# Transformer layer with two gated FFNs, latent and differential attention

A Trainium2 kernel in Tile, and a series of changes to it. Each change is traced through the code, then its result is given.

The kernel runs a gated FFN, a mixer with latent and differential attention plus four gated branches, and a second gated FFN, each closed by a layer norm. Every fp32 operand of the projections is split into a high and a low part by `split`, and pairs of 512-column projections are formed from seven block products (`seven`) and ordinary ones (`plain`) that accumulate in PSUM banks named by `PLACES`. A `Plan` lists these units as items; loads and splits run ahead of the issued unit, `behind` holds calls that lag, and `at` and `later` place side work at given items or steps. Almost all large tiles share the tag `act` with `SLOTS = 41` slots, among them the weight ring, the input forms, the snapshots and the residual rows. The order of the calls in the code fixes who reads which write, and the tile framework derives the semaphores from it.

## The inputs

The reference program's inputs, by name, type and shape:

~~~text
x: float32 [1, 256, 2048]
positions: int32 [1, 256]
ln1_g: float32 [1, 2048]
ln1_b: float32 [1, 2048]
ffn1_w_gate: float32 [1, 2048, 5632]
ffn1_w_up: float32 [1, 2048, 5632]
ffn1_w_down: float32 [1, 5632, 2048]
w_in: float32 [1, 2048, 8256]
mla_q_norm_g: float32 [1, 512]
mla_w_uq: float32 [1, 512, 1536]
mla_kv_norm_g: float32 [1, 512]
mla_w_uk: float32 [1, 512, 1024]
mla_w_uv: float32 [1, 512, 1024]
diff_lambda_q1: float32 [1, 128]
diff_lambda_k1: float32 [1, 128]
diff_lambda_q2: float32 [1, 128]
diff_lambda_k2: float32 [1, 128]
diff_subln_g: float32 [1, 256]
w_branch_mla: float32 [1, 1024, 2048]
w_branch_diff: float32 [1, 1024, 2048]
w_out: float32 [1, 2048, 2048]
ln2_g: float32 [1, 2048]
ln2_b: float32 [1, 2048]
ffn2_w_gate: float32 [1, 2048, 5632]
ffn2_w_up: float32 [1, 2048, 5632]
ffn2_w_down: float32 [1, 5632, 2048]
ln3_g: float32 [1, 2048]
ln3_b: float32 [1, 2048]
~~~

## The kernel

This version passes the check below. Parts that the changes do not touch are left out, as marked.

~~~python
import heapq
import math
from collections import deque
from contextlib import ExitStack
import concourse.bass as bass
import concourse.tile as tile
from concourse import mybir
from concourse.masks import make_identity
from concourse._compat import with_exitstack
F32 = mybir.dt.float32
F32R = mybir.dt.float32r
I32 = mybir.dt.int32
AF = mybir.ActivationFunctionType
ALU = mybir.AluOpType
AX = mybir.AxisListType
P = 128
T = 256
D = 2048
DFF = 5632
KD = D // P
KF = DFF // P
RANK = 512
ROPE = 64
HALF = ROPE // 2
MH = 8
DH = 4
DV = 256
G = 2
SLOTS = 41
LAG = 7
RING = 10
PRIOR = 300
WARM = 16
ALPHA = 2.0 ** 0.25
LN_EPS = 1e-5
RMS_EPS = 1e-6
LAMBDA_INIT = 0.8 - 0.6 * math.exp(-0.0)
MLA_SCALE = 192 ** -0.5
DIFF_SCALE = 128 ** -0.5
SLOPES = [2.0 ** (-2.0 * (h + 1)) for h in range(DH)]
NEG = -3.0e38
MAGIC = 12582912.0
INV_2PI = 0.15915494309189535
HALF_PI = math.pi / 2.0
PI_LO = 3.1415925
# ... lines 46 to 54 left out
def layer_kernel(ctx: ExitStack, tc: tile.TileContext, a: dict, out: bass.AP):
    nc = tc.nc
    V, S, GP, PE = nc.vector, nc.scalar, nc.gpsimd, nc.tensor
    const = ctx.enter_context(tc.tile_pool(name="const", bufs=1))
    wpool = ctx.enter_context(tc.tile_pool(name="wpool", bufs=1))
    apool = ctx.enter_context(tc.tile_pool(name="apool", bufs=1))
    small = ctx.enter_context(tc.tile_pool(name="small", bufs=1))
    psum = ctx.enter_context(tc.tile_pool(name="psum", bufs=1, space=bass.MemoryType.PSUM))
    uid = [0]
    def nm(s):
        uid[0] += 1
        return f"{s}_{uid[0]}"
    def act_tile(shape, dt=F32, name="act"):
        return apool.tile(shape, dt, tag="act", name=nm(name), bufs=SLOTS)
    def tmp_tile(shape, name="tmp", dt=F32):
        return small.tile(shape, dt, tag="tmp", name=nm(name), bufs=6)
    def sm(n, name="sm", dt=F32):
        return small.tile([P, n], dt, tag="sm", name=nm(name), bufs=24)
    def mm_bank(name="mm"):
        return psum.tile([P, 512], F32, tag="bank", name=nm(name), bufs=8)
    def tr_bank(name="tr"):
        return mm_bank(name)
    ident = const.tile([P, P], F32, name="ident")
    make_identity(nc, ident)
    warm = tr_bank()
    mask = const.tile([P, 384], F32, name="mask")
# ... lines 81 to 85 left out
    step = [0]
    def later(n, fn):
        uid[0] += 1
        heapq.heappush(todo, (step[0] + n, uid[0], fn))
    def tick():
        step[0] += 1
        while todo and todo[0][0] <= step[0]:
            heapq.heappop(todo)[2]()
    def flush():
        while todo:
            heapq.heappop(todo)[2]()
# ... lines 97 to 104 left out
        def raw(self, q):
            if q not in self.raws:
                self.raws[q] = act_tile([P, 2, 512], F32, self.name + "raw")
            return self.raws[q]
        def quad(self, q, b):
            if (q, b) not in self.tiles:
                self.tiles[q, b] = act_tile([P, 2, 4, P], F32R, self.name)
            t = self.tiles[q, b]
            return t[:, 0], t[:, 1]
        def put(self, q, b, src, i0=0, n=4):
            hi, lo = self.quad(q, b)
            hi, lo = hi[:, i0:i0 + n, :], lo[:, i0:i0 + n, :]
            if len(src.shape) == 4:
                hi, lo = (v.rearrange("p k (i c) -> p k i c", i=4) for v in (hi, lo))
            split(hi, lo, src)
            self.ready.update((4 * q + i0 + i, b) for i in range(n))
        def at(self, which, k, b):
            assert (k, b) in self.ready, (self.name, k, b)
            return self.tiles[k // 4, b][:, which, k % 4, :]
        def sevens(self, d, blocks=False):
            ra, rc = self.raw(2 * d), self.raw(2 * d + 1)
            at = self.forms.setdefault(d, {})
            st = {}
            def k_first(v):
                return v.rearrange("p (k i c) -> p k i c", k=4, i=4) if blocks else v
            def of_raw(r, b):
                return r[:, b, :].rearrange("p (i k c) -> p k i c", i=4, k=4) if blocks else r[:, b, :]
            def keep(p, hi, lo):
                at[p] = [v.rearrange("p (k t) -> p k t", k=4) for v in (hi, lo)]
            def sums():
                a0, a1, c0, c1 = (of_raw(r, b) for r in (ra, rc) for b in range(2))
                fa = st["a"] = act_tile([P, 2, 512], F32, "fa")
                fb = st["b"] = act_tile([P, 2, 512], F32, "fb")
                f5, f6, f7, f3 = (k_first(f[:, i, :]) for f in (fa, fb) for i in range(2))
                for out, in0, in1 in ((f5, a1, c1), (f7, a1, a0), (f6, a0, f5), (f3, c0, f6)):
                    V.tensor_tensor(out=out, in0=in0, in1=in1, op=ALU.subtract)
            def pair(src, p0, p1):
                hi, lo = (act_tile([P, 2, 512], F32R, "xs") for _ in range(2))
                if src is None and blocks:
                    for b in range(2):
                        split(k_first(hi[:, b, :]), k_first(lo[:, b, :]), of_raw(rc, b))
                else:
                    split(hi, lo, rc if src is None else src)
                for i, p in enumerate((p0, p1)):
                    keep(p, hi[:, i, :], lo[:, i, :])
            def minus():
                t = act_tile([P, 2, 512], F32R, "xs")
                n = tmp_tile([P, 512], "neg")
                S.mul(k_first(n), of_raw(ra, 0), -1.0)
                split(t[:, 0, :], t[:, 1, :], n)
                keep(1, t[:, 0, :], t[:, 1, :])
            return [minus, lambda: pair(None, 2, 4), sums, lambda: pair(st["a"], 5, 6), lambda: pair(st["b"], 7, 3)]
    def split(hi, lo, src):
        S.copy(hi, src)
        V.tensor_tensor(out=lo, in0=src, in1=hi.bitcast(F32), op=ALU.subtract)
# ... lines 160 to 162 left out
    ahead = [0, 0]
    def set_ring(n):
        while len(ring) > n:
            ring.pop(0)
        while len(ring) < n:
            ring.insert(0, [act_tile([P, 1024], F32R, "wring") for _ in range(2)])
    def catch_up(n):
        while len(behind) > n:
            behind.popleft()()
# ... lines 172 to 187 left out
    def look(n_loaded, n_prepared):
        ahead[:] = [n_loaded, n_prepared]
        advance(n_loaded, n_prepared)
# ... lines 191 to 200 left out
    def next_pair():
# ... lines 202 to 205 left out
        return pair
    def products(o, xs, pair, first, last):
        wh, wl = pair
        whole = [(x, wh[:, g, :]) for g, (xh, xl) in enumerate(xs) for x in (xh, xl)]
# ... lines 210 to 212 left out
    def project(w, x, k_tiles, width, done, k0=0, hook=None):
# ... lines 214 to 222 left out
        def one(j):
            st = {}
            def load():
                st["raw"] = wpool.tile([P, G * width], F32, tag="raw", name=nm("raw"), bufs=4)
                nc.sync.dma_start(st["raw"], w[j])
            def prep():
                pair = [t[:, :G * width] for t in next_pair()]
                split(*pair, st["raw"])
                st["pair"] = [t.rearrange("p (g n) -> p g n", g=G) for t in pair]
# ... lines 232 to 236 left out
    PLACES = {"chain": {1: "X", 6: "X", 7: "X", 5: "Z", 2: "Y", 4: "W", 3: "Z", (0, 0): "Y", (0, 1): "W",
# ... lines 238 to 242 left out
    class Plan:
        def __init__(self):
            self.items, self.before, self.attached, self.made = [], {}, {}, {}
        def at(self, i, fn, inline=False):
            assert i >= 0, i
            (self.before if inline else self.attached).setdefault(i, []).append(fn)
        def ahead_of(self, i, fn):
            self.made.setdefault(i, []).append(fn)
        def run(self):
# ... lines 252 to 257 left out
    def one_lag():
        lag[0] = 0
        catch_up(0)
        set_ring(6)
        look(3, 4)
    class Pair:
        def __init__(self, x, ws, kind, widths=(512, 512)):
            self.x, self.w, self.kind, self.widths = x, ws, kind, widths
            self.places = PLACES[kind]
            self.banks = {}
            self.blocks = {}
            self.seen = set()
            self.k0 = 0
        def bank(self, what):
            n = self.places[what]
            first = n not in self.banks
            if first:
                self.banks[n] = mm_bank()
            return self.banks[n], first
        def seven(self, d, p, then=None):
            fresh = {1: ("A", 0, 0), 2: ("E", 0, 2), 3: ("D", 1, 2)}
            src = {1: "A", 5: "A", 6: "A", 4: "A", 2: "E", 3: "D", 7: "D"}[p]
            joins = {6: "D", 4: "E"}
            adds = {1: "A", 6: "D"}
            def one(s):
                st = {}
                def load():
                    n, n0, o = fresh[p]
                    t = self.blocks[n, s] = act_tile([P, 1024], F32, "sraw")
                    nc.sync.dma_start(t, self.w[n0][4 * d + o + s])
                def prep():
                    t = self.blocks[src, s]
                    if p in joins:
                        V.tensor_tensor(out=t, in0=t, in1=self.blocks[joins[p], s], op=ALU.add)
                    pair = next_pair()
                    split(*pair, t)
                    st["pair"] = [v.rearrange("p (g n) -> p g n", g=G) for v in pair]
                    if p in adds:
                        nc.gpsimd.dma_start(self.blocks[adds[p], s], self.w[1][4 * d + s], accum_op=ALU.add)
                def now():
                    o, first = self.bank(p)
                    xh, xl = self.x.forms[d][p]
                    products(o, [(xh[:, 2 * s + g], xl[:, 2 * s + g]) for g in range(G)], st["pair"], first, s == 1)
                    if s == 1 and then is not None:
                        then()
                unit(load if p in fresh else None, prep, now)
            return [lambda s=s: one(s) for s in range(2)]
        def plain(self, n, j, then=None, apart=False):
            return [lambda: self.plain_unit(n, j, then, apart)]
        def plain_unit(self, n, j, then, apart):
            st = {}
            width = self.widths[n]
            def load():
                st["raw"] = wpool.tile([P, G * width], F32, tag="raw", name=nm("raw"), bufs=4)
                nc.sync.dma_start(st["raw"], self.w[n][j])
            def prep():
                pair = [v[:, :G * width] for v in next_pair()]
                split(*pair, st["raw"])
                st["pair"] = [v.rearrange("p (g n) -> p g n", g=G) for v in pair]
            def half(b):
                o, first = self.bank((n, b))
                ks = [self.k0 + 2 * j + g for g in range(G)]
                products(o[:, :width], [(self.x.at(0, k, b), self.x.at(1, k, b)) for k in ks], st["pair"], first, True)
                if then is not None:
                    then(b)
            if apart:
                unit(load, prep, lambda: half(0), lambda: half(1))
            else:
                unit(load, prep, lambda: (half(0), half(1)))
    def snapshots():
        ts = [act_tile([P, 2, 512], F32, "snap") for _ in range(2)]
        return [t[:, i, :] for t in ts for i in range(2)]
    ORDER = (1, 2, None, 5, None, 3, 6, None, 4, 7, None)
    EVEN = (1, None, 2, None, 3, None, 5, None, (6, 0), None, (6, 1), None, 4, None, 7)
    def weave(order, sevens, plains):
        plains = list(plains)
        sparse = len(plains) < order.count(None)
        r, seen = [], 0
        for i in order:
            if i is None:
                seen += 1
                if not sparse or seen % 2 == 0:
                    r.append(plains.pop(0))
            elif isinstance(i, int):
                r += sevens[i]
            else:
                r.append(sevens[i[0]][i[1]])
        return r + plains
    def group(x, w0, w1, done):
        pr = Pair(x, (w0, w1), "chain")
        bk = pr.banks
        end = KD // G
        st = {}
        def snap(i, n):
            def f():
                if "t" not in st:
                    st["t"] = snapshots()
                S.copy(st["t"][i], bk[n])
            return f
        def last0(b):
            done(0, b, bk["YW"[b]], st["t"][2 * b], ALU.subtract)
        def last1(b):
            if b == 0:
                done(1, 0, bk["Z"], st["t"][1], ALU.add)
            else:
                done(1, 1, bk["X"], st["t"][3], ALU.add)
        thens = {1: snap(0, "X"), 6: snap(1, "X"), 7: snap(2, "X"), 5: snap(3, "Z")}
        sevens = {p: pr.seven(0, p, thens.get(p)) for p in range(1, 8)}
        plains = [f for n, last in enumerate((last0, last1)) for j in range(4, end)
                  for f in pr.plain(n, j, last if j == end - 1 else None)]
        return weave(ORDER, sevens, plains)
    def opening(x, ws, done, widths=(512, 512)):
        pr = Pair(x, ws, "open", widths)
        end = KD // G
        def last(n):
            return lambda b: done(n, b, pr.banks[("YW", "ZV", "XQ")[n][b]])
        return [f for q in range(KD // 4) for n in range(len(ws)) for j in (2 * q, 2 * q + 1)
                for f in pr.plain(n, j, last(n) if j == end - 1 else None, True)]
    def rows_to_quad(src, b, x, q, gain=None, shift=None):
        t = tr_bank()
        for i in range(4):
            PE.transpose(t[:, i * P:(i + 1) * P], src[:, i * P:(i + 1) * P], ident)
        if gain is not None:
            full = x.raw(q)[:, b, :] if q in x.kept else tmp_tile([P, 512], "full")
            for i in range(4):
                k = 4 * q + i
# ... lines 384 to 387 left out
    def rstd(v, eps, n, between=None):
# ... lines 389 to 393 left out
        V.tensor_scalar(out=w, in0=v, scalar1=eps, scalar2=-4.0, op0=ALU.add, op1=ALU.mult)
        if between is not None:
            between()
        y = sm(n, "y")
        V.reciprocal(y, sd)
        t = sm(n, "t")
        if n == 1:
            V.scalar_tensor_tensor(out=t, in0=y, scalar=w, in1=y, op0=ALU.mult, op1=ALU.mult)
        else:
            y2 = sm(n, "y2")
            V.tensor_tensor(out=y2, in0=y, in1=y, op=ALU.mult)
# ... lines 405 to 407 left out
        return f
    def halves(residual, prior, gap, got, done=None, raw=False):
        rows = {}
        def row(i, h):
            t = rows[i, h] = act_tile([P, 1024], F32, "gb")
            nc.gpsimd.dma_start(t, prior[i][0:1, h * 1024:(h + 1) * 1024].partition_broadcast(P))
            later(6, lambda: S.mul(t, t, ALPHA))
        def fetch(b, h):
            t = act_tile([P, 1024], F32, "z")
            nc.gpsimd.dma_start(t, residual[b, :, h * 1024:(h + 1) * 1024])
            got(b, h, t)
            if raw:
                later(8, lambda: S.mul(t, t, ALPHA))
            if prior is None:
                return
            for i, op in ((0, ALU.mult), (1, ALU.add)):
                later(7 + i, lambda i=i, op=op: V.tensor_tensor(out=t, in0=t, in1=rows[i, h], op=op))
            if done is not None:
                later(9, lambda: done(b, h, t))
        n = 0
        for h in range(2):
            jobs = [] if prior is None else [lambda i=i, h=h: row(i, h) for i in range(2)]
            for f in jobs + [lambda b=b, h=h: fetch(b, h) for b in range(2)]:
                later(n, f)
                n += gap
    def polish(res, prior):
        def back(b, h, t):
            nc.gpsimd.dma_start(res[b, :, h * 1024:(h + 1) * 1024], t)
        halves(res, prior, 12, lambda b, h, t: None, back)
    class LayerNorm:
        def __init__(self, scale, residual, last, each, x=None, cols=None, prior=None, raw=False):
# ... lines 439 to 441 left out
            if cols is not None:
                self.cols = [small.tile([P, KD], F32, tag="cols", name=nm("cols"), bufs=4) for _ in range(2)]
# ... lines 444 to 446 left out
            self.z = [[None, None], [None, None]]
            def got(b, h, t):
                self.z[b][h] = t
            halves(residual, prior, 8 if prior is None else 3, got, raw=raw)
            self.rows = last
            self.gb = None
            self.stats = [small.tile([P, 4, 6], F32, tag="bn", name=nm("bn"), bufs=4) for _ in range(2)]
# ... lines 454 to 458 left out
        def at(self, c, b):
            return self.z[b][c // 2][:, (c % 2) * 512:(c % 2) * 512 + 512]
        def join(self, c, b, src, sign):
            z = self.at(c, b)
            V.scalar_tensor_tensor(out=z, in0=src, scalar=sign * self.scale, in1=z, op0=ALU.mult, op1=ALU.add)
        def evac(self, c, b, bank):
            z = self.at(c, b)
            with tc.high_priority(offset=PRIOR):
# ... lines 467 to 474 left out
                if c == 3:
                    self.normalise(b)
            if c == 3 and self.cols is not None:
                self.turn(b)
        def normalise(self, b):
            mv = sm(2, "mv")
            V.bn_aggr(mv, self.stats[b].rearrange("p a s -> p (a s)"))
            zs = [self.at(c, b) for c in range(4)]
            if self.cols is None:
                gs, bs = ([self.gb[i][c // 2][:, (c % 2) * 512:(c % 2) * 512 + 512] for c in range(4)] for i in range(2))
                def center(c):
                    V.scalar_tensor_tensor(out=zs[c], in0=zs[c], scalar=mv[:, 0:1], in1=gs[c],
                                           op0=ALU.subtract, op1=ALU.mult)
                r = rstd(mv[:, 1:2], LN_EPS, 1, lambda: center(0))
                for c in range(4):
# ... lines 490 to 496 left out
            for c in range(4):
                V.tensor_scalar(out=zs[c], in0=zs[c], scalar1=mv[:, 0:1], scalar2=r,
                                op0=ALU.subtract, op1=ALU.mult)
                self.each(b, c, zs[c])
        def turn(self, b):
            def one(c):
                rows_to_quad(self.at(c, b), b, self.x, c, *self.cols)
            if b == 0:
# ... lines 505 to 507 left out
                lag[0] = 0
            else:
                for c in range(4):
                    later(4 + c, lambda c=c: one(c))
                lag[0] = LAG
    def ffn(n, x, wgu, wdn, residual, rows, each, first=None, nxt=None, cols=None, prior=None):
        hb = {}
        hT = dram.tile([KF // 4, 2, P, 512], F32, name=f"hT{n}")
# ... lines 516 to 521 left out
        def half(c, b, up, gate):
# ... lines 523 to 529 left out
            if c % 2 == 1:
                later(2, lambda: put_h(b, q))
        def gu_done(c, b, bank):
            half(c, b, bank[:, 256:512], bank[:, 0:256])
        def sum_done(c, b, bank, snap, op):
            t = tmp_tile([P, 512], "gus")
            V.tensor_tensor(out=t, in0=bank, in1=snap, op=op)
            half(c, b, t[:, 256:512], t[:, 0:256])
        plan = Plan()
        items, at, ahead_of = plan.items, plan.at, plan.ahead_of
        items += opening(x, (wgu[0], wgu[1]), gu_done)
        for p in range(1, KF // 4):
            items += group(x, wgu[2 * p], wgu[2 * p + 1],
                           lambda n_, b, bank, snap, op, p=p: sum_done(2 * p + n_, b, bank, snap, op))
        for i, f in enumerate(x.sevens(0)):
            (ahead_of if first is not None else at)(i + 10, f)
        if first is not None:
            first(at, ahead_of)
        if prior is not None:
            at(KD + 22, lambda: polish(residual, prior))
        at(16, one_lag)
        hx = [Acts("h") for _ in range(2)]
        st = {}
        def get(i, q):
            nc.scalar.dma_start(hx[i].raw(q), hT[q].rearrange("b p f -> p b f"))
        def put(i, q, b):
            hx[i].put(q, b, hx[i].raw(q)[:, b, :].rearrange("p (i k c) -> p k i c", i=4, k=4))
        def take(i, q):
            at(len(items) - 16, lambda: get(i, q))
            for b in range(2):
                at(len(items) - 4 + b, lambda b=b: put(i, q, b))
        for i, (c0, c1) in enumerate(((0, 1), (2, 3))):
            pr = Pair(hx[i], (wdn[c0], wdn[c1]), "stream")
            bk = pr.banks
            sums = {}
            def gather(p, i=i, c0=c0, c1=c1, bk=bk, sums=sums):
                ln = st["ln"]
                if p == 1:
                    sums["t"] = snapshots()
                s1, s2, s3, q5 = sums["t"]
                def more(n, out, bank, src, c, b, sign):
                    def f():
                        if bank is not None:
                            V.tensor_tensor(out=out, in0=bk[bank], in1=src, op=ALU.add)
                        ln.join(c, b, out, sign)
                    later(n, f)
                if p == 1:
                    S.copy(s1, bk["U1"])
                    more(1, s1, None, None, c0, 0, -1.0)
                if p == 6:
                    V.tensor_tensor(out=s2, in0=bk["U6"], in1=s1, op=ALU.add)
                if p == 7:
                    more(1, s3, "U7", s2, c0, 1, -1.0)
                    more(3, s2, "Q", s2, c1, 0, 1.0)
                    more(5, s3, "Q", s3, c1, 1, 1.0)
            def ends(n, i=i, c0=c0, c1=c1, bk=bk):
                names = (("Y", "W"), ("Z", "V"))[n]
                return lambda b: st["ln"].evac((c0, c1)[n], b, bk[names[b]])
            def lone(q, ns=(0, 0, 1, 1), apart=False, i=i, pr=pr):
                if (q, 0) not in pr.seen:
                    pr.seen.add((q, 0))
                    take(i, q)
                js = {0: [2 * q, 2 * q + 1], 1: [2 * q, 2 * q + 1]}
                r = []
                for n in ns:
                    j = js[n].pop(0)
                    r += pr.plain(n, j, ends(n) if j == KF // G - 1 else None, apart)
                return r
            def seven(d, qs, last, i=i, pr=pr, gather=gather):
                t = len(items)
                at(t - 18, lambda: get(i, 2 * d))
                at(t - 16, lambda: get(i, 2 * d + 1))
                for k, f in enumerate(hx_forms(i, d)):
                    at(t + (-5, -3, 0, 6, 3)[k], f)
                for m, q in enumerate(qs):
                    at(t - 12 + 12 * m, lambda q=q: get(i, q))
                    for b in range(2):
                        at(t - 1 + b + 11 * m, lambda q=q, b=b: put(i, q, b))
                plains = [f for q in qs for n in range(2) for g in range(2) for f in pr.plain(n, 2 * q + g)]
                sevens = {p: pr.seven(d, p, (lambda p=p: gather(p)) if last else None) for p in range(1, 8)}
                return weave(EVEN, sevens, plains)
            def hx_forms(i, d):
                box = []
                def step(k):
                    if not box:
                        box.extend(hx[i].sevens(d, True))
                    box[k]()
                return [lambda k=k: step(k) for k in range(5)]
            if i == 0:
                at(len(items) + 2, lambda: st.update(ln=LayerNorm(0.5, residual, rows, each, nxt, cols, None, prior is None)))
            items += lone(4)
            items += seven(0, (5, 6), False)
            items += lone(7)
            if i == 0:
# ... lines 624 to 628 left out
                items += lone(10)
            else:
                items += seven(1, (8,), True)
                if rows is not None:
                    for k in range(4):
                        at(len(items) - 6 + 2 * k, lambda k=k: st["ln"].take_row(k % 2, k // 2))
# ... lines 635 to 639 left out
    def at_unit(u, fn):
        def hook(j):
            if j == u:
                fn()
        return hook
    def widen():
        look(3, 2)
        set_ring(RING)
        lag[0] = LAG
    bias = [const.tile([P, 384], F32, name=f"bias{h}") for h in range(DH)]
    sincos = const.tile([P, 2, 2, HALF], F32, name="sincos")
    lam = const.tile([P, 1], F32, name="lam")
    subg = const.tile([P, DV], F32, name="subg")
# ... lines 653 to 712 left out
    def rope(dst1, dst2, src, b, heads):
        v = src.rearrange("p (h j i) -> p h j i", h=heads, j=2)
        n = heads * ROPE
        tc_ = tmp_tile([P, heads, 2, HALF], "ropec")
        ts_ = tmp_tile([P, heads, 2, HALF], "ropes")
        sin = sincos[:, b, 0, :].unsqueeze(1).unsqueeze(1).to_broadcast([P, heads, 2, HALF])
        cos = sincos[:, b, 1, :].unsqueeze(1).unsqueeze(1).to_broadcast([P, heads, 2, HALF])
        V.tensor_tensor(out=tc_, in0=v, in1=cos, op=ALU.mult)
        V.tensor_tensor(out=ts_, in0=v, in1=sin, op=ALU.mult)
        V.tensor_tensor(out=dst1, in0=tc_[:, :, 0, :], in1=ts_[:, :, 1, :], op=ALU.subtract)
        V.tensor_tensor(out=dst2, in0=ts_[:, :, 0, :], in1=tc_[:, :, 1, :], op=ALU.add)
    def to_cols(row, dst, b, n):
        t = tr_bank()
        for i in range(n):
            PE.transpose(t[:, i * P:(i + 1) * P], row[:, i * P:(i + 1) * P], ident)
        S.copy(dst[:, 0:n, b * P:(b + 1) * P], t[:, :n * P].rearrange("p (i t) -> p i t", i=n))
    def softmax(s, scale, bias_t):
# ... lines 730 to 736 left out
        p = small.tile([P, 384], F32, tag="p", name=nm("p"), bufs=3)
# ... lines 738 to 743 left out
    SEG = ((0, P), (P, 384))
    def p_cols(p):
# ... lines 746 to 748 left out
        pt = small.tile([P, 384], F32, tag="p", name=nm("pt"), bufs=3)
        S.copy(pt, t[:, 0:384])
        return pt
    def mixer(x, norm):
# ... lines 753 to 755 left out
        cn = Acts("cn")
        krT = act_tile([P, 2, T], F32, "krT")
        plan = Plan()
        items, at = plan.items, plan.at
        def c_norm(b, i):
# ... lines 761 to 767 left out
            V.scalar_tensor_tensor(out=c, in0=c, scalar=r, in1=gain[:, i * RANK:(i + 1) * RANK],
                                   op0=ALU.mult, op1=ALU.mult)
            later(4, lambda: rows_to_quad(c, b, cn, i))
        def c_done(n, b, bank):
            lo, hi = ((0, 512), (512, 800), (800, 1024))[n]
            S.copy(c_row[b][:, lo:hi], bank[:, 0:hi - lo])
            if n == 0:
                later(1 + 2 * b, lambda: c_norm(b, 0))
            if n == 2:
                kr_done(b, bank[:, hi - lo:hi - lo + ROPE])
                later(1 + 2 * b, lambda: c_norm(b, 1))
        def kr_done(b, bank):
            kr = tmp_tile([P, T], "kr_row")
            V.memset(kr[:, 64:192], 0.0)
            rope(kr[:, 0:32].unsqueeze(1), kr[:, 32:64].unsqueeze(1), bank, b, 1)
            V.tensor_copy(kr[:, 192:256], kr[:, 0:64])
            later(5, lambda: to_cols(kr, krT, b, 2))
        def parks(n, name):
            return [dram.tile([2, P, 512], F32, name=f"{name}{c}") for c in range(n)]
        def park_cols(t, dst):
            tr = tr_bank()
            for i in range(4):
                PE.transpose(tr[:, i * P:(i + 1) * P], t[:, i * P:(i + 1) * P], ident)
            u = tmp_tile([P, 512], "turned")
            S.copy(u, tr)
            nc.gpsimd.dma_start(dst, u)
        def fetch_cols(park):
            t = act_tile([P, 4, T], F32, "cols4")
            for b in range(2):
                nc.scalar.dma_start(t[:, :, b * P:(b + 1) * P], park[b].rearrange("p (k t) -> p k t", k=4))
            return t
        def fetch_rows(park):
            t = act_tile([P, 2, 512], F32, "rows4")
            nc.scalar.dma_start(t, park.rearrange("b p f -> p b f"))
            return t
        def summed(park, as_cols):
            def done(n, b, bank, snap, op):
                t = tmp_tile([P, 512], "sum")
                V.tensor_tensor(out=t, in0=bank, in1=snap, op=op)
                if as_cols:
                    later(2, lambda: park_cols(t, park[n][b]))
                else:
                    nc.gpsimd.dma_start(park[n][b], t)
            return done
        def short(ws, k0, finish):
            pr = Pair(cn, ws, "open")
            pr.k0 = k0
            def last(n):
                def f(b):
                    finish(n, b, pr.banks[("YW", "ZV")[n][b]])
                return f
            for j in range(2):
                for n in range(2):
                    if ws[n] is not None:
                        items.extend(pr.plain(n, j, last(n) if j == 1 else None))
        def copied(park, as_cols):
            def finish(n, b, bank):
                t = tmp_tile([P, 512], "copy")
                S.copy(t, bank)
                if as_cols:
                    later(2, lambda: park_cols(t, park[n][b]))
                else:
                    nc.gpsimd.dma_start(park[n][b], t)
            return finish
        qp, kp, vp, dqp, dkp, dvp = (parks(2, n) for n in ("q", "k", "v", "dq", "dk", "dv"))
        qrp = parks(1, "qr")[0]
        omp, odp = parks(2, "om"), parks(2, "od")
        gp = [parks(2, f"gate{f}_") for f in range(4)]
        def qr_finish(n, b, bank):
            t = tmp_tile([P, 512], "qr")
            tv = t.rearrange("p (h j i) -> p h j i", h=MH, j=2)
            rope(tv[:, :, 0, :], tv[:, :, 1, :], bank, b, MH)
            later(3, lambda: park_cols(t, qrp[b]))
        items += opening(x, [a[f"wc{n}"][0] for n in range(3)], c_done, (512, 288, 288))
        for i, f in enumerate(x.sevens(0)):
            at(i + 17, f)
        at(len(items), one_lag)
        items += group(x, a["wdq"][0], a["wdq"][1], summed(dqp, True))
        short((a["wuq"][0], a["wuq"][1]), 0, copied(qp, True))
        short((a["wuq"][2], None), 0, qr_finish)
        short((a["wuk"][0], a["wuk"][1]), 4, copied(kp, True))
        short((a["wuv"][0], a["wuv"][1]), 4, copied(vp, False))
        t_mla = len(items)
        items += group(x, a["wdk"][0], a["wdk"][1], summed(dkp, True))
        items += group(x, a["wdv"][0], a["wdv"][1], summed(dvp, False))
        t_diff = len(items)
# ... lines 854 to 858 left out
        def mla_head(h):
            st = {}
            def scores():
                s = tr_bank()
                for b, (lo, hi) in enumerate(SEG):
                    n = hi - lo
                    qT, kT, _ = sets["mla", h // 4]
                    PE.matmul(s[:, lo:hi], qT[:, h % 4, b * P:(b + 1) * P], kT[:, h % 4, 0:n],
                              start=True, stop=False)
                    PE.matmul(s[:, lo:hi], sets["qr"][:, h // 2, b * P:(b + 1) * P], krT[:, h % 2, 0:n],
                              start=False, stop=True)
                p, r = softmax(s, MLA_SCALE, mask)
                for b, (lo, hi) in enumerate(SEG):
                    V.tensor_scalar(out=p[:, lo:hi], in0=p[:, lo:hi], scalar1=r[:, b:b + 1], scalar2=None,
                                    op0=ALU.mult)
                st["p"] = p
            def turn():
                st["pt"] = p_cols(st["p"])
            def values():
                pt = st["pt"]
                o = tr_bank()
                v = [sets["mla", h // 4][2][:, b, (h % 4) * P:(h % 4 + 1) * P] for b in range(2)]
                PE.matmul(o[:, 0:T], v[0], pt[:, 0:T], start=True, stop=False)
                PE.matmul(o[:, P:T], v[1], pt[:, T:384], start=False, stop=True)
                u = tmp_tile([P, T], "omu")
                S.copy(u, o[:, 0:T])
                nc.gpsimd.dma_start(omp[h // 4][:, :, (h % 4) * P:(h % 4 + 1) * P].rearrange("b p t -> p b t"),
                                    u.rearrange("p (b t) -> p b t", b=2))
            return scores, turn, values
        def diff_head(h):
            st = {}
            def scores():
                pr = []
                for m in range(2):
                    s = tr_bank()
                    i = 2 * h + m
                    for b, (lo, hi) in enumerate(SEG):
                        dqT, dkT, _ = sets["diff", i // 4]
                        PE.matmul(s[:, lo:hi], dqT[:, i % 4, b * P:(b + 1) * P],
                                  dkT[:, i % 4, 0:hi - lo], start=True, stop=True)
                    pr.append(softmax(s, DIFF_SCALE, bias[h]))
                (p1, r1), (p2, r2) = pr
                rl = sm(2, "rl")
                V.tensor_scalar(out=rl, in0=r2, scalar1=lam, scalar2=None, op0=ALU.mult)
                for b, (lo, hi) in enumerate(SEG):
                    V.tensor_scalar(out=p2[:, lo:hi], in0=p2[:, lo:hi], scalar1=rl[:, b:b + 1], scalar2=None,
                                    op0=ALU.mult)
                    V.scalar_tensor_tensor(out=p1[:, lo:hi], in0=p1[:, lo:hi], scalar=r1[:, b:b + 1],
                                           in1=p2[:, lo:hi], op0=ALU.mult, op1=ALU.subtract)
                st["p"] = p1
            def turn():
                st["pt"] = p_cols(st["p"])
            def values():
                pt = st["pt"]
                o = tr_bank()
                dvh = [sets["diff", h // 2][2][:, b, (h % 2) * DV:(h % 2 + 1) * DV] for b in range(2)]
                PE.matmul(o[:, 0:DV], pt[:, 0:P], dvh[0], start=True, stop=True)
                PE.matmul(o[:, DV:2 * DV], pt[:, P:T], dvh[0], start=True, stop=False)
                PE.matmul(o[:, DV:2 * DV], pt[:, T:384], dvh[1], start=False, stop=True)
                ss = sm(2, "oss")
                junk = tmp_tile([P, 512], "junk")
                for b in range(2):
                    S.activation(junk[:, b * DV:(b + 1) * DV], o[:, b * DV:(b + 1) * DV], AF.Square,
                                 accum_out=ss[:, b:b + 1])
                ms = sm(2, "oms")
                V.tensor_scalar(out=ms, in0=ss, scalar1=1.0 / DV, scalar2=None, op0=ALU.mult)
                r = rstd(ms, RMS_EPS, 2)
                orow = tmp_tile([P, 512], "orow")
                for b in range(2):
                    V.scalar_tensor_tensor(out=orow[:, b * DV:(b + 1) * DV], in0=o[:, b * DV:(b + 1) * DV],
                                           scalar=r[:, b:b + 1], in1=subg, op0=ALU.mult, op1=ALU.mult)
                st["o"] = orow
            def turn2():
                t = tr_bank()
                for i in range(4):
                    PE.transpose(t[:, i * P:(i + 1) * P], st["o"][:, i * P:(i + 1) * P], ident)
                u = tmp_tile([P, 512], "odu")
                S.copy(u, t)
                nc.gpsimd.dma_start(odp[h // 2][:, :, (h % 2) * 256:(h % 2 + 1) * 256].rearrange("b p t -> p b t"),
                                    u.rearrange("p (b t) -> p b t", b=2))
            return scores, turn, values, turn2
        def take(kind, c, i):
            got = sets[kind, c] = []
            parks_of = (qp, kp, vp) if kind == "mla" else (dqp, dkp, dvp)
            for n, (f, p) in enumerate(zip((fetch_cols, fetch_cols, fetch_rows), parks_of)):
                at(i + 2 * n, lambda f=f, p=p: got.append(f(p[c])))
        at(t_mla + 7, lambda: sets.update(qr=fetch_cols(qrp)))
        for c in range(2):
            take("mla", c, t_mla + 8 + 22 * c)
            take("diff", c, t_diff + 10 + 20 * c)
        for h in range(MH):
            for i, f in enumerate(mla_head(h)):
                at(t_mla + 18 + 6 * h + (0, 5, 9)[i], f)
        for h in range(DH):
            for i, f in enumerate(diff_head(h)):
                at(t_diff + 24 + 10 * h + (0, 7, 12, 18)[i], f)
        def back(x_, park, q, i):
            st = {}
            at(i, lambda: st.update(t=fetch_rows(park[q])))
            for b in range(2):
                at(i + 8 + b, lambda b=b: x_.put(q, b, st["t"][:, b, :].rearrange("p (k t) -> p k t", k=4)))
        end = len(items)
        back(om, omp, 0, end - 44)
        back(om, omp, 1, end - 37)
        back(od, odp, 0, end - 28)
        back(od, odp, 1, end - 12)
        gates = {}
        def gate(f):
            for i in range(2):
                gate_half(f, i)
        def gate_half(f, i):
            gates[f, i] = fetch_rows(gp[f][i])
        at(end - 16, lambda: gate_half(0, 0), True)
        at(end - 8, lambda: gate_half(0, 1), True)
        plan.run()
        yq = Acts("y")
        def branch(f):
            g0, g1 = gates[f, 0], gates[f, 1]
            def done0(b, bank):
                V.tensor_tensor(out=g0[:, b, :], in0=bank, in1=g0[:, b, :], op=ALU.mult)
            def done1(b, bank):
                V.tensor_tensor(out=g1[:, b, :], in0=bank, in1=g1[:, b, :], op=ALU.mult)
                V.tensor_tensor(out=g0[:, b, :], in0=g0[:, b, :], in1=g1[:, b, :], op=ALU.add)
                later(5, lambda: rows_to_quad(g0[:, b, :], b, yq, f))
            def open_gates():
                for t in (g0, g1):
                    S.activation(t, t, AF.Sigmoid)
            project(a["wbm"][f], om, MH, 512, done0, hook=at_unit(2, lambda: making.append(open_gates)))
            project(a["wbd"][f], od, MH, 512, done1)
        for f in range(4):
            if f < 3:
                gate(f + 1)
            if f == 1:
                ln = norm()
            branch(f)
        return yq, ln
    dram = ctx.enter_context(tc.tile_pool(name="dram", bufs=1, space=bass.MemoryType.DRAM))
    res = [dram.tile([2, P, D], F32, name=f"res{i}") for i in range(2)]
    xq = Acts("x", (0, 1))
    def first(at, ahead_of):
        for i, q, b in ((0, 0, 0), (1, 0, 1), (3, 1, 0), (4, 1, 1), (6, 2, 0), (7, 2, 1), (9, 3, 0), (10, 3, 1)):
            raw = xq.raw(q)[:, b, :]
            at(i, lambda raw=raw, q=q, b=b: nc.sync.dma_start(raw, a["xT"][q, b]), True)
            ahead_of(4 * q + b, lambda raw=raw, q=q, b=b: xq.put(q, b, raw.rearrange("p (k t) -> p k t", k=4)))
    set_ring(RING)
    look(3, 4)
    lag[0] = 1
    def keep(i):
        def each(b, c, z):
            nc.gpsimd.dma_start(res[i][b, :, c * 512:(c + 1) * 512], z)
        return each
    h1 = Acts("h1", (0, 1))
    ffn(1, xq, a["gu1"], a["dn1"], a["x"], None, keep(0), first, h1, (a["ln1_gc"], a["ln1_bc"]))
    h2 = Acts("h2", (0, 1))
    yq, ln = mixer(h1, lambda: LayerNorm(1.0, res[0], None, keep(1), h2, (a["ln2_gc"], a["ln2_bc"]),
                                         (a["ln1_g"], a["ln1_b"])))
    for c in range(4):
        project(a["w_out"][c], yq, KD, 512, lambda b, bank, c=c: ln.evac(c, b, bank),
                hook=at_unit(0, widen) if c == 3 else None)
    ffn(2, h2, a["gu2"], a["dn2"], res[1], (a["ln3_g"], a["ln3_b"]),
        lambda b, c, z: nc.sync.dma_start(out[b * P:(b + 1) * P, c * 512:(c + 1) * 512], z),
# ... lines 1020 to 1023 left out
def _chunks(w, width):
    k, n = w.shape
    return w.reshape(k // (G * P), G, P, n // width, width).transpose(3, 0, 2, 1, 4).reshape(
        n // width, k // (G * P), P, G * width)
# ... lines 1028 to 1070 left out
def _build(arrays):
# ... lines 1072 to 1074 left out
    aps = {k: nc.dram_tensor(f"in_{k}_dram", v.shape, mybir.dt.from_np(v.dtype), kind="ExternalInput").ap()
           for k, v in arrays.items()}
    out = nc.dram_tensor("out_0_dram", (T, D), F32, kind="ExternalOutput").ap()
# ... lines 1078 to 1087 left out
~~~

## The check

Each version is built for the chip and then run in the instruction-level simulator with its race detector on. The run must end, and the outputs must be finite and agree with the reference within bounds. A version can fail by a data race (a PSUM bank conflict among them), a semaphore race, a deadlock, NaN or inf, wrong values, a read of memory that it has not written, or a refusal by the build. The simulator fills memory that was never written with NaN and refuses most reads of bytes that still belong to an earlier tile. Tile gives a tile its slot at its first write; tiles of one tag take their slots in the order in which the code first writes them, while other ready work may be reordered; a deadlock over slots is found when the kernel is built.

## Change 1, to the kernel above

~~~diff
--- before.py
+++ after.py
@@ -781,7 +781,7 @@
             V.memset(kr[:, 64:192], 0.0)
             rope(kr[:, 0:32].unsqueeze(1), kr[:, 32:64].unsqueeze(1), bank, b, 1)
             V.tensor_copy(kr[:, 192:256], kr[:, 0:64])
-            later(5, lambda: to_cols(kr, krT, b, 2))
+            later(3, lambda: to_cols(kr, krT, b, 2))
         def parks(n, name):
             return [dram.tile([2, P, 512], F32, name=f"{name}{c}") for c in range(n)]
         def park_cols(t, dst):
@@ -937,21 +937,19 @@
                 nc.gpsimd.dma_start(odp[h // 2][:, :, (h % 2) * 256:(h % 2 + 1) * 256].rearrange("b p t -> p b t"),
                                     u.rearrange("p (b t) -> p b t", b=2))
             return scores, turn, values, turn2
-        def take(kind, c, i):
-            got = sets[kind, c] = []
-            parks_of = (qp, kp, vp) if kind == "mla" else (dqp, dkp, dvp)
-            for n, (f, p) in enumerate(zip((fetch_cols, fetch_cols, fetch_rows), parks_of)):
-                at(i + 2 * n, lambda f=f, p=p: got.append(f(p[c])))
+        def take(kind, c):
+            q, k, v = (qp, kp, vp) if kind == "mla" else (dqp, dkp, dvp)
+            sets[kind, c] = (fetch_cols(q[c]), fetch_cols(k[c]), fetch_rows(v[c]))
         at(t_mla + 7, lambda: sets.update(qr=fetch_cols(qrp)))
         for c in range(2):
-            take("mla", c, t_mla + 8 + 22 * c)
-            take("diff", c, t_diff + 10 + 20 * c)
+            at(t_mla + 8 + 22 * c, lambda c=c: take("mla", c))
+            at(t_diff + 10 + 20 * c, lambda c=c: take("diff", c))
         for h in range(MH):
             for i, f in enumerate(mla_head(h)):
                 at(t_mla + 18 + 6 * h + (0, 5, 9)[i], f)
         for h in range(DH):
             for i, f in enumerate(diff_head(h)):
-                at(t_diff + 24 + 10 * h + (0, 7, 12, 18)[i], f)
+                at(t_diff + 24 + 10 * h + (0, 7, 11, 16)[i], f)
         def back(x_, park, q, i):
             st = {}
             at(i, lambda: st.update(t=fetch_rows(park[q])))
~~~

The change runs `to_cols` for `kr` two steps sooner, fetches all three tiles of a `take` at one item instead of spacing them, and moves `values` and `turn2` of `diff_head` earlier. Two things are to be checked: whether every park is written before `take` reads it, and whether the `act` slots taken by three back-to-back fetches come free without waiting on work placed behind them.

The `opening` gives 24 items, each `group` 22 and the four `short` calls 14, so `t_mla` is 60 and `t_diff` is `t_mla + 44`. `copied(kp, True)` ends at `t_mla - 5` and parks two steps later; `copied(vp, False)` sends its DMA at `t_mla - 1`; `take("mla", 0)` runs at `t_mla + 8`. `summed(dkp, True)` parks by `t_mla + 23` and `summed(dvp, False)` by `t_diff - 1`, both before `t_diff + 10`. Every park is written earlier in the code than its fetch, and the tracked dependency orders the DMAs.

`one_lag` leaves 6 ring pairs, 12 tiles. `x` keeps 4 quads and 7 form tiles, a group has 2 snapshots and 6 `sraw` blocks, and `krT` and the `qr` tile add 2. At most two sets overlap, for example `mla` 0 and 1 at `t_mla + 30`: 6 tiles. The sum is 39 of 41, so three fetches in a row take slots whose last readers stand earlier.

`kr_done` fills all of `kr` before it calls `later`. The steps of `diff_head`, 0, 7, 11 and 16, still rise, and the next `scores`, at 10, takes the `p` slots of `p1` and `p2`, whose last readers stand at 7 and 0.

Verdict: it passes the check.

Result: the version passed the check.

## Change 2, on top of change 1

~~~diff
--- before.py
+++ after.py
@@ -327,7 +327,7 @@
     def snapshots():
         ts = [act_tile([P, 2, 512], F32, "snap") for _ in range(2)]
         return [t[:, i, :] for t in ts for i in range(2)]
-    ORDER = (1, 2, None, 5, None, 3, 6, None, 4, 7, None)
+    ORDER = (1, None, 2, None, 5, 3, 6, None, 4, None, 7)
     EVEN = (1, None, 2, None, 3, None, 5, None, (6, 0), None, (6, 1), None, 4, None, 7)
     def weave(order, sevens, plains):
         plains = list(plains)
@@ -542,7 +542,7 @@
             items += group(x, wgu[2 * p], wgu[2 * p + 1],
                            lambda n_, b, bank, snap, op, p=p: sum_done(2 * p + n_, b, bank, snap, op))
         for i, f in enumerate(x.sevens(0)):
-            (ahead_of if first is not None else at)(i + 10, f)
+            (ahead_of if first is not None else at)(i + (14 if first is not None else 10), f)
         if first is not None:
             first(at, ahead_of)
         if prior is not None:
@@ -600,7 +600,7 @@
                 at(t - 18, lambda: get(i, 2 * d))
                 at(t - 16, lambda: get(i, 2 * d + 1))
                 for k, f in enumerate(hx_forms(i, d)):
-                    at(t + (-5, -3, 0, 6, 3)[k], f)
+                    at(t - 7 + k, f)
                 for m, q in enumerate(qs):
                     at(t - 12 + 12 * m, lambda q=q: get(i, q))
                     for b in range(2):
~~~

The change reorders the units of a `group` through `ORDER`, starts `x.sevens(0)` four items later in the first `ffn`, and makes the `hx` forms at consecutive items before `t`. Two things are to be checked: whether every slice of `st["t"]` that `last0` reads is written before it runs, and whether the 41 `act` slots hold the `hx` forms made that early.

`group` makes eight plain units, `n = 0` with `j` 4 to 7 first, and `ORDER` has four `None`s, so the fourth `None` is the unit whose `then` is `last0`. The tuple now ends `4, None, 7`: that unit is item 15 of the group, and product 7 fills items 16 and 17. `prepared.popleft()` keeps this order. `thens` writes slice 0 after product 1, slice 3 after 5, slice 1 after 6 and slice 2 after 7. `last0(1)` therefore passes `st["t"][2]` before `snap(2, "X")` has run.

Slices 2 and 3 are the halves of the second tile of `snapshots`. `snap(3, "Z")` gave it a slot but filled only `t[:, 1, :]`. When `sum_done` reads the other half as `in1`, those bytes still belong to the slot's earlier tile, and the read is refused. A chip would subtract stale bytes from bank `W`.

The slots do hold: 12 ring tiles, 9 tiles of the `hx` steps and 18 others make 39 of 41.

Verdict: it reads memory that it has not written, or goes out of bounds.

Result: the version read memory that it had not written, or went out of bounds.

~~~text
RuntimeError: Attempt to read data for sbuf tensor snap_82_507 (id: 88) accessed memory that's potentially conflicting with
  - xraw_23_127 (line 68, id: 36)
~~~

## Change 3, to the kernel above

~~~diff
--- before.py
+++ after.py
@@ -327,7 +327,7 @@
     def snapshots():
         ts = [act_tile([P, 2, 512], F32, "snap") for _ in range(2)]
         return [t[:, i, :] for t in ts for i in range(2)]
-    ORDER = (1, 2, None, 5, None, 3, 6, None, 4, 7, None)
+    ORDER = (1, None, 2, None, 5, 3, 6, None, 4, None, 7)
     EVEN = (1, None, 2, None, 3, None, 5, None, (6, 0), None, (6, 1), None, 4, None, 7)
     def weave(order, sevens, plains):
         plains = list(plains)
@@ -354,16 +354,18 @@
                     st["t"] = snapshots()
                 S.copy(st["t"][i], bk[n])
             return f
-        def last0(b):
-            done(0, b, bk["YW"[b]], st["t"][2 * b], ALU.subtract)
+        def first_chunk():
+            snap(2, "X")()
+            for b in range(2):
+                done(0, b, bk["YW"[b]], st["t"][2 * b], ALU.subtract)
         def last1(b):
             if b == 0:
                 done(1, 0, bk["Z"], st["t"][1], ALU.add)
             else:
                 done(1, 1, bk["X"], st["t"][3], ALU.add)
-        thens = {1: snap(0, "X"), 6: snap(1, "X"), 7: snap(2, "X"), 5: snap(3, "Z")}
+        thens = {1: snap(0, "X"), 6: snap(1, "X"), 7: first_chunk, 5: snap(3, "Z")}
         sevens = {p: pr.seven(0, p, thens.get(p)) for p in range(1, 8)}
-        plains = [f for n, last in enumerate((last0, last1)) for j in range(4, end)
+        plains = [f for n, last in enumerate((None, last1)) for j in range(4, end)
                   for f in pr.plain(n, j, last if j == end - 1 else None)]
         return weave(ORDER, sevens, plains)
     def opening(x, ws, done, widths=(512, 512)):
@@ -600,7 +602,7 @@
                 at(t - 18, lambda: get(i, 2 * d))
                 at(t - 16, lambda: get(i, 2 * d + 1))
                 for k, f in enumerate(hx_forms(i, d)):
-                    at(t + (-5, -3, 0, 6, 3)[k], f)
+                    at(t - 7 + k, f)
                 for m, q in enumerate(qs):
                     at(t - 12 + 12 * m, lambda q=q: get(i, q))
                     for b in range(2):
~~~

The change reorders the units of a `group` through `ORDER`, moves the first chunk's `done` calls from `last0` into `first_chunk` after product 7, and makes the `hx` forms at consecutive items before `t`. Two things are to be checked: whether the `act` slots suffice for the earlier `hx` forms, and whether banks `Y` and `W` hold all their products when `first_chunk` reads them.

The `hx_forms` steps at `t - 7` to `t - 3` write 1, 2, 2, 2 and 2 `act` tiles, 9 with `fa` and `fb`. `one_lag` has left 12 ring tiles. Beside them stand, at a `seven(1, ...)`, at most 2 raws of `2 * d` and `2 * d + 1`, 1 raw for the next `q`, 3 tiles of the lone `q`, 2 quads and 2 form tiles of the units just ending, 4 `z` tiles and 4 `sraw` blocks. That makes 39 of 41, so no first write waits for a reader behind it.

In the group, the four `None`s are the `n = 0` plain units, at items 2, 5, 12 and 15. Product 2 is at items 3 and 4, product 4 at 13 and 14, product 7 at 16 and 17. `PLACES` gives `Y` product 2 and `(0, 0)`, and `W` product 4 and `(0, 1)`; `bank` reports `first` once per bank, whichever unit opens it. `first_chunk` runs with the second unit of product 7, so both banks are complete, and its own `snap(2, "X")()` fills slice 2 before `done` reads it.

Verdict: it passes the check.

Result: the version passed the check.

## Change 4, to the kernel above

~~~diff
--- before.py
+++ after.py
@@ -600,7 +600,7 @@
                 at(t - 18, lambda: get(i, 2 * d))
                 at(t - 16, lambda: get(i, 2 * d + 1))
                 for k, f in enumerate(hx_forms(i, d)):
-                    at(t + (-5, -3, 0, 6, 3)[k], f)
+                    at(t - 7 + k, f)
                 for m, q in enumerate(qs):
                     at(t - 12 + 12 * m, lambda q=q: get(i, q))
                     for b in range(2):
@@ -951,7 +951,7 @@
                 at(t_mla + 18 + 6 * h + (0, 5, 9)[i], f)
         for h in range(DH):
             for i, f in enumerate(diff_head(h)):
-                at(t_diff + 24 + 10 * h + (0, 7, 12, 18)[i], f)
+                at(t_diff + 24 + 10 * h + (0, 7, 11, 16)[i], f)
         def back(x_, park, q, i):
             st = {}
             at(i, lambda: st.update(t=fetch_rows(park[q])))
~~~

The change makes the five steps of `hx_forms` at consecutive items before `t`, and moves `values` and `turn2` of `diff_head` one and two items earlier. Two things are to be checked: whether the `act` slots suffice while the earlier `hx` forms are live, and whether the `p` and `tmp` tiles of each head are written before, and kept until, `values` and `turn2` read them.

At `t - 7` to `t - 3` the five steps write 1, 2, 2, 2 and 2 `act` tiles: 9, two of them `fa` and `fb`, which die once both pairs are split. The rest of the list at a `seven(1, ...)` is 12 ring tiles, 2 raws for the forms, 1 raw for the next `q`, 3 tiles of the lone `q`, 2 quads and 2 form tiles of the units just ending, 4 `z` tiles and 4 `sraw` blocks. Together they make 39, and `SLOTS` is 41. The slots suffice without any wait on later code.

From `t_diff + 24 + 10 * h`, `scores`, `turn`, `values` and `turn2` stand at 0, 7, 11 and 16, so `pt` precedes its reader by four items and `orow` by five. `scores` of the next head, at 10, writes two `p` tiles while this head's `pt` waits for 11: three tiles, and the tag has `bufs=3`. The next `turn`, at 17, writes its `pt` after the read at 11, and the next `values`, at 21, follows `turn2`, so only `orow` and `odu` of the heads' `tmp` tiles meet, two of 6.

Verdict: it passes the check.

Result: the version passed the check.

## Change 5, on top of change 4

~~~diff
--- before.py
+++ after.py
@@ -327,7 +327,7 @@
     def snapshots():
         ts = [act_tile([P, 2, 512], F32, "snap") for _ in range(2)]
         return [t[:, i, :] for t in ts for i in range(2)]
-    ORDER = (1, 2, None, 5, None, 3, 6, None, 4, 7, None)
+    ORDER = (1, None, 2, None, 5, 3, 6, None, 4, None, 7)
     EVEN = (1, None, 2, None, 3, None, 5, None, (6, 0), None, (6, 1), None, 4, None, 7)
     def weave(order, sevens, plains):
         plains = list(plains)
~~~

The change reorders `ORDER`, so that the plain units of a `group` fall at other points among the seven products. Two things are to be checked: whether bank `Z` holds product 5 alone when `snap(3, "Z")` copies it, and whether each slice of `st["t"]` is written by its `snap` before `last0` or `last1` passes it to `done`.

`PLACES` puts products 5 and 3 into bank `Z`, and the plain units of `n = 0` into `Y` and `W`. `snap(3, "Z")` is the `then` of product 5: `now` calls it straight after the products of unit `s == 1`. `ORDER` places 3 behind 5, and `prepared.popleft()` gives the calls in that order. Bank `Z` therefore holds product 5 alone when it is copied.

`weave` has eight plain units for four `None`s, so the fourth `None` is `n = 0`, `j = 7`, whose `then` is `last0`. In the tuple it stands before 7, at item 15 of the group against items 16 and 17. Only `snap(2, "X")`, after product 7, writes slice 2, yet `last0(1)` passes `st["t"][2]` to `done` at item 15.

That slice is `t[:, 0, :]` of the second snapshot tile. The tile got its slot from `snap(3, "Z")`, which wrote `t[:, 1, :]` alone. The `in1=snap` read in `sum_done` meets bytes that an earlier tile of the slot still owns and is refused; a chip would subtract stale numbers from `W`.

Verdict: it reads memory that it has not written, or goes out of bounds.

Result: the version read memory that it had not written, or went out of bounds.

~~~text
RuntimeError: Attempt to read data for sbuf tensor snap_82_507 (id: 88) accessed memory that's potentially conflicting with
  - fa_56_315 (line 68, id: 65)
~~~

## Change 6, on top of change 3

~~~diff
--- before.py
+++ after.py
@@ -602,7 +602,7 @@
                 at(t - 18, lambda: get(i, 2 * d))
                 at(t - 16, lambda: get(i, 2 * d + 1))
                 for k, f in enumerate(hx_forms(i, d)):
-                    at(t - 7 + k, f)
+                    at(t + (-5, -3, 0, 6, 3)[k], f)
                 for m, q in enumerate(qs):
                     at(t - 12 + 12 * m, lambda q=q: get(i, q))
                     for b in range(2):
@@ -1002,7 +1002,7 @@
             raw = xq.raw(q)[:, b, :]
             at(i, lambda raw=raw, q=q, b=b: nc.sync.dma_start(raw, a["xT"][q, b]), True)
             ahead_of(4 * q + b, lambda raw=raw, q=q, b=b: xq.put(q, b, raw.rearrange("p (k t) -> p k t", k=4)))
-    set_ring(RING)
+    set_ring(7)
     look(3, 4)
     lag[0] = 1
     def keep(i):
~~~

The change returns the steps of `hx_forms` to their spaced offsets around `t` and starts the kernel with a ring of 7 pairs instead of `RING`. Two things are to be checked: whether no pair from `next_pair` is rewritten before the `products` that use it are issued, and whether each `hx` form is made before the product in `EVEN` that reads it.

`look(3, 4)` prepares 4 units ahead, the unit being issued holds one pair, and `lag[0] = 1` leaves one call in `behind`: 4 + 1 + 1 = 6 unread pairs for a ring of 7. The same sum in `widen`, 2 + 1 + 7, gives its `RING` of 10. At item 16 `one_lag` empties `behind` with `catch_up(0)` and needs 4 + 1 pairs of 6. A pair that `set_ring` drops stays reachable through `st["pair"]`. No pair is rewritten before its products are issued.

Item `t` is the first unit of product 1. Form 1 is made at `t - 5`, forms 2 and 4 at `t - 3`, the sums at `t`, forms 7 and 3 at `t + 3`, forms 5 and 6 at `t + 6`. With eight plain units `EVEN` reads 2 at `t + 3`, 3 at `t + 6`, 5 at `t + 9`. With the four of `(8,)`, `sparse` pulls these to `t + 2`, `t + 5` and `t + 7`, then 6, 4 and 7 at `t + 10`, `t + 13` and `t + 15`. Each form precedes its reader.

Verdict: it passes the check.

Result: the version passed the check.

## Change 7, to the kernel above

~~~diff
--- before.py
+++ after.py
@@ -327,7 +327,7 @@
     def snapshots():
         ts = [act_tile([P, 2, 512], F32, "snap") for _ in range(2)]
         return [t[:, i, :] for t in ts for i in range(2)]
-    ORDER = (1, 2, None, 5, None, 3, 6, None, 4, 7, None)
+    ORDER = (1, None, 2, None, 5, 3, 6, None, 4, None, 7)
     EVEN = (1, None, 2, None, 3, None, 5, None, (6, 0), None, (6, 1), None, 4, None, 7)
     def weave(order, sevens, plains):
         plains = list(plains)
@@ -1000,7 +1000,7 @@
             raw = xq.raw(q)[:, b, :]
             at(i, lambda raw=raw, q=q, b=b: nc.sync.dma_start(raw, a["xT"][q, b]), True)
             ahead_of(4 * q + b, lambda raw=raw, q=q, b=b: xq.put(q, b, raw.rearrange("p (k t) -> p k t", k=4)))
-    set_ring(RING)
+    set_ring(7)
     look(3, 4)
     lag[0] = 1
     def keep(i):
~~~

The change reorders the units of a `group` through `ORDER` and starts the kernel with a ring of 7 pairs instead of `RING`. Two things are to be checked: whether a ring of 7 covers the pairs prepared ahead and those still unread under `look(3, 4)` and `lag[0] = 1`, and whether the `st["t"]` slices that `last0` reads are written before it runs.

Under `look(3, 4)` four units are prepared ahead; one pair belongs to the unit being issued and `lag[0] = 1` leaves one call in `behind`. That is 6 unread pairs against a ring of 7. At item 16 `one_lag` calls `catch_up(0)` before `set_ring(6)`, and then 4 + 1 pairs are enough. The ring holds.

`thens` fills slice 0 of `st["t"]` after product 1, slice 3 after 5, slice 1 after 6, slice 2 after 7. The group's first four plain units, `n = 0` with `j` 4 to 7, take the four `None`s, and the last of them carries `last0`. The tuple ends `4, None, 7`, so `last0` runs at item 15 while product 7 and `snap(2, "X")` come at items 16 and 17. `last0(1)` hands the unwritten `st["t"][2]` to `done`.

It is the first half of the second tile of `snapshots`; `snap(3, "Z")` wrote the other half and so took the slot. `sum_done` reads bytes that are still an earlier tile's, and the simulator refuses. On a chip stale data would enter the difference with bank `W`.

Verdict: it reads memory that it has not written, or goes out of bounds.

Result: the version read memory that it had not written, or went out of bounds.

~~~text
RuntimeError: Attempt to read data for sbuf tensor snap_76_501 (id: 82) accessed memory that's potentially conflicting with
  - x_26_143 (line 68, id: 39)
~~~

## Change 8, on top of change 6

~~~diff
--- before.py
+++ after.py
@@ -953,7 +953,7 @@
                 at(t_mla + 18 + 6 * h + (0, 5, 9)[i], f)
         for h in range(DH):
             for i, f in enumerate(diff_head(h)):
-                at(t_diff + 24 + 10 * h + (0, 7, 12, 18)[i], f)
+                at(t_diff + 24 + 10 * h + (0, 7, 11, 16)[i], f)
         def back(x_, park, q, i):
             st = {}
             at(i, lambda: st.update(t=fetch_rows(park[q])))
@@ -1002,7 +1002,7 @@
             raw = xq.raw(q)[:, b, :]
             at(i, lambda raw=raw, q=q, b=b: nc.sync.dma_start(raw, a["xT"][q, b]), True)
             ahead_of(4 * q + b, lambda raw=raw, q=q, b=b: xq.put(q, b, raw.rearrange("p (k t) -> p k t", k=4)))
-    set_ring(7)
+    set_ring(RING)
     look(3, 4)
     lag[0] = 1
     def keep(i):
~~~

The change moves `values` and `turn2` of `diff_head` one and two items earlier and starts the kernel with `RING` pairs instead of 7. Two things are to be checked: whether the `act` slots left beside a ring of 10 pairs suffice through the opening of the first `ffn`, and whether `pt` and `orow` are written before `values` and `turn2` read them.

`set_ring(RING)` makes 10 pairs, 20 of the 41 `act` tiles. `first` adds 4 raws and `xq.put` 8 quads; `x.sevens(0)` adds 7 form tiles plus `fa` and `fb`. The sum, 20 + 4 + 8 + 9, is 41 with nothing given back. The `sraw` blocks come on top, but they serve items 16 and on, while `opening` spends four items on each `q`: the readers of quads 0 and 1 end with the lagging call of item 7 and return 4 tiles, enough for the four blocks of products 1 and 2. At item 16 `one_lag` drops four pairs. The slots suffice.

`diff_head` is placed at 0, 7, 11 and 16 from `t_diff + 24 + 10 * h`. `turn` ends with `S.copy(pt, t[:, 0:384])`, all 384 columns that `values` reads four items later. `values` fills `orow` in two halves of `DV = 256`, and `turn2` reads its four blocks five items later. The next head's `scores`, at 10, adds two `p` tiles to the unread `pt`: three, equal to `bufs=3`.

Verdict: it passes the check.

Result: the version passed the check.

## Change 9, to the kernel above

~~~diff
--- before.py
+++ after.py
@@ -781,7 +781,7 @@
             V.memset(kr[:, 64:192], 0.0)
             rope(kr[:, 0:32].unsqueeze(1), kr[:, 32:64].unsqueeze(1), bank, b, 1)
             V.tensor_copy(kr[:, 192:256], kr[:, 0:64])
-            later(5, lambda: to_cols(kr, krT, b, 2))
+            later(3, lambda: to_cols(kr, krT, b, 2))
         def parks(n, name):
             return [dram.tile([2, P, 512], F32, name=f"{name}{c}") for c in range(n)]
         def park_cols(t, dst):
@@ -951,7 +951,7 @@
                 at(t_mla + 18 + 6 * h + (0, 5, 9)[i], f)
         for h in range(DH):
             for i, f in enumerate(diff_head(h)):
-                at(t_diff + 24 + 10 * h + (0, 7, 12, 18)[i], f)
+                at(t_diff + 24 + 10 * h + (0, 7, 11, 16)[i], f)
         def back(x_, park, q, i):
             st = {}
             at(i, lambda: st.update(t=fetch_rows(park[q])))
~~~

The change runs `to_cols` for `kr` after three steps instead of five and moves `values` and `turn2` of `diff_head` one and two items earlier. Two things are to be checked: whether `kr` is complete when `to_cols` reads it and `krT` gets its `act` slot at the new place, and whether the `p` and `tmp` slots still turn over between successive heads without a circular wait.

`kr_done` fills columns 64:192 by `memset`, 0:32 and 32:64 by `rope`, and 192:256 by `tensor_copy`, all before its call of `later`. `to_cols` transposes 0:128 and 128:256, so it reads a complete row after three steps. `krT` takes its slot at that `S.copy`, once `one_lag` at item 24 has cut the ring to 12 tiles. With 4 quads and 7 forms of `x`, 6 `sraw` blocks, 2 snapshots, 4 `cn` quads, two `c_row` rows and one tile for `gain`, if these are `act` tiles, that is at most 38, so `krT` fits in 41.

Head `h` writes two `p` tiles at 0 and `pt` at 7, and `values` reads `pt` at 11. The next `scores`, at 10, needs two slots: those of `p1`, last read by `turn` at 7, and `p2`, last read in `scores`. With the unread `pt` that makes 3 of 3. The next `pt`, at 17, follows the read at 11. `orow` lives from 11 to 16, where `odu` joins it, two of the 6 `tmp` slots. Every slot is returned by earlier code, so no circle closes.

Verdict: it passes the check.

Result: the version passed the check.
